# A change to a kernel

A Trainium2 kernel in raw Bass. Each change is traced through the code before it is run; then its result is given, and at the end why.

## The inputs

From the reference program:

~~~python
D_MODEL = 1024
BATCH = 1
SEQ = 256
DEPTH = 1
D_RNN = 1024
RNN_BLOCKS = 8
RNN_BLOCK_W = D_RNN // RNN_BLOCKS
CONV_W = 4
LRU_C = 8.0
N_HEADS = 8
HEAD_DIM = 128
D_ATTN = N_HEADS * HEAD_DIM
ROT_DIM = HEAD_DIM // 4
ROPE_THETA = 500000.0
DILATED_GROUPS = ((128, 1), (512, 4), (2048, 16))
NEG_INF = -1e30
IN_WIDTHS = (D_RNN, D_RNN, D_ATTN, D_ATTN, D_ATTN, D_ATTN, D_MODEL, D_MODEL)
D_IN = sum(IN_WIDTHS)
IN_SPLITS = [int(s) for s in np.cumsum(IN_WIDTHS)[:-1]]
NORM_EPS = 1e-6
DEPTH_2 = 2
PLE_DIM = 256
D_FF = 2816
EPS = 1e-6
ROPE_THETA_2 = 10000.0
RET_THETA = 10000.0
N_NORMS = 7
A_HEADS = 4
A_DK = 128
A_DV = 128
A_CHUNK = 64
B_Q_HEADS = 8
B_KV_HEADS = 2
B_HEAD_DIM = 64
B_WINDOW = 128
B_BLOCK = 128
C_HEADS = 4
C_DK = 256
C_DV = 512
C_CHUNK = 128
N_EVEN = (DEPTH_2 + 1) // 2
N_ODD = DEPTH_2 // 2
A_KW = A_HEADS * A_DK
A_VW = A_HEADS * A_DV
B_QW = B_Q_HEADS * B_HEAD_DIM
B_KW = B_KV_HEADS * B_HEAD_DIM
EVEN_IN = 2 * A_KW + 2 * A_VW + B_QW + 2 * B_KW
def setup_inputs(seed=0):
    out = dict(first_inputs(seed))
    for name, value in second_inputs(seed + 1).items():
        if name != "x":
            out[name + "_2"] = value
    return out
def setup_inputs(seed=0):
    import zlib
    import numpy as np
    out = dict(_drawn_inputs(seed))
    spreads = {}
    factors = {'g_norm': 8.0,
     'b_mod': 4.484,
     'b_gate': 27.388,
     'conv_b': 7.419,
     'b_a': 63.762,
     'b_x': 50.495,
     'hgrn_lb_2': 6.031}
    for name, (base, spread) in spreads.items():
        noise = np.random.default_rng([zlib.crc32(name.encode()), seed]).standard_normal(out[name].shape)
        drawn = base * np.exp(spread * noise) if base else spread * noise
        out[name] = __import__('jax').numpy.asarray(drawn.astype(out[name].dtype))
    for name, factor in factors.items():
        out[name] = (out[name] * factor).astype(out[name].dtype)
    return out
~~~

## The kernel

This version passes the check below. Parts that the changes do not touch are left out, as marked.

~~~python
import math
from contextlib import ExitStack
import numpy as np
import concourse.bass as bass
from concourse import mybir
from concourse.alu_op_type import AluOpType as ALU
F32 = mybir.dt.float32
F32R = mybir.dt.float32r
I32 = mybir.dt.int32
ACT = mybir.ActivationFunctionType
AX_X = mybir.AxisListType.X
P = 128
SEQ, D = 256, 1024
TOK = SEQ // P
KC = D // P
UNIT = 2048
RING = 4
BANK = 512
# ... lines 19 to 22 left out
CONV_W = 4
# ... lines 24 to 30 left out
B_HEADS, B_HD, B_KV = 8, 64, 2
C_HEADS, C_DK, C_DV = 4, 256, 512
FREQ1, FREQB, FREQC = ROT1 // 2, B_HD // 2, C_DK // 2
FREQS = FREQ1 + FREQB + FREQC
# ... lines 35 to 37 left out
N_MOD1, N_MOD2 = 8, 4
# ... lines 39 to 49 left out
SLOTS = 8 * 11
HEAD_SLOT = 38
CONV = ((11, 12, 13), (51, 52, 53))
# ... lines 53 to 59 stand in the diff
SWA_MIXES = (15, 17, 20, 22)
ODD_Q, ODD_K, ODD_G0, ODD_G1, ODD_V0, ODD_V1, ODD_O0, ODD_O1 = range(8)
# ... lines 62 to 65 left out
COL, _at = {}, 0
for _name, _n in (("c", 8), ("g_norm", 8), ("b_mod", 16), ("conv_w", 32), ("conv_b", 8), ("b_a", 8),
                  ("b_x", 8), ("lam", 8), ("lb", 8)):
# ... lines 69 to 74 stand in the diff
            return ctx.enter_context(nc.semaphore(name))
        base = [(nc.sbuf_usable_end - nc.sbuf_bytes_remaining + 31) // 32 * 32]
        def placed(name, shape, dtype, at):
            return nc.alloc_sbuf_tensor_at(name, shape, dtype, offset=at)
        def sb(name, shape, dtype=F32):
            at = base[0]
            base[0] += (4 * int(np.prod(shape[1:])) + 31) // 32 * 32
            assert base[0] <= nc.sbuf_usable_end, (name, base[0], nc.sbuf_usable_end)
            return placed(name, shape, dtype, at)
        raw = sb("raw", [P, RING, UNIT])
        whi = sb("whi", [P, RING, UNIT], F32R)
        wlo = sb("wlo", [P, RING, UNIT], F32R)
        mod_raw = placed("mod_raw", [P, N_MOD1, UNIT], F32, base[0] - 8 * RING * UNIT)
        h = sb("h", [P, TOK, D])
        xn = sb("xn", [P, TOK, D])
        feed_hi = sb("feed_hi", [P, KC, SEQ], F32R)
        feed_lo = sb("feed_lo", [P, KC, SEQ], F32R)
        g_at = base[0]
        gpre = sb("gpre", [P, D])
        gpost = sb("gpost", [P, D])
# ... lines 95 to 102 stand in the diff
        sp8 = sb("sp8", [P, KC])
        nsp8 = sb("nsp8", [P, KC])
# ... lines 105 to 111 stand in the diff
        pre_ms = sb("pre_ms", [P, TOK])
        pre_rs = sb("pre_rs", [P, TOK])
        ss = sb("ss", [P, 4])
        ms = sb("ms", [P, 4])
        rs = sb("rs", [P, 4])
# ... lines 117 to 122 left out
        nm = sb("nm", [P, HEADS, TOK])
        den = sb("den", [P, HEADS, TOK])
# ... lines 125 to 131 stand in the diff
        sink_b = sb("sink_b", [P, B_HEADS])
        onorm_a = sb("onorm_a", [P, P])
# ... lines 134 to 139 left out
        base[0] = pool_at
        qk_at = base[0]
        qT = sb("qT", [P, HEADS, SEQ])
        kT = sb("kT", [P, HEADS, SEQ])
        sgr = placed("sgr", [P, TOK, D], F32, qk_at)
        sga = placed("sga", [P, TOK, D], F32, qk_at + 4 * TOK * D)
# ... lines 146 to 152 stand in the diff
        mod_part = placed("mod_part", [P, 2 * D], F32, yat_at)
        sz_at = base[0]
        sz = sb("sz", [P, KC, SEQ])
        full = placed("full", [P, KC, SEQ], F32, sz_at)
# ... lines 157 to 174 left out
        ones = sb("ones", [P, P])
        base[0] = pool_at
# ... lines 177 to 183 left out
        base[0] = pool_at
        base[0] = pool_at + 4 * TOK * D
# ... lines 186 to 215 left out
        base[0] = pool_at
# ... lines 217 to 224 left out
        ropec_b = sb("ropec_b", [P, C_HEADS, 2, FREQC])
        acc = [ctx.enter_context(nc.psum_tensor(f"acc{t}", [P, 2 * BANK], F32)) for t in range(TOK)]
# ... lines 227 to 234 stand in the diff
        pre_loaded, post_loaded = sem("pre_loaded"), sem("post_loaded")
        ple_loaded = sem("ple_loaded")
        stored = sem("stored")
        hi_ready = sem("hi_ready")
        lo_ready = sem("lo_ready")
        unit_used = sem("unit_used")
# ... lines 241 to 248 stand in the diff
        turned = [sem(f"turned{i}") for i in range(2)]
        moved = [sem(f"moved{i}") for i in range(2)]
        fed_hi = sem("fed_hi")
        staged_act, staged_dve = sem("staged_act"), sem("staged_dve")
        ss_ready, rstd_ready = sem("ss_ready"), sem("rstd_ready")
# ... lines 254 to 258 left out
        c_ready, first_fed = sem("c_ready"), sem("first_fed")
# ... lines 260 to 285 left out
        ple_done, ple_out = sem("ple_done"), sem("ple_out")
        def lanes(t):
# ... lines 288 to 300 stand in the diff
        block = ctx.enter_context(nc.Block())
        @block.scalar
        def _(act):
            n = {"u": 0, "e": [0, 0], "first": 0, "used": 0, "tb": 0, "ss": 0, "h": 0, "ple": 0, "mix": 0, "pre": 0}
            def hi(times=1, it=None):
                for _ in range(times):
                    u = n["u"]
                    n["u"] += 1
                    if u >= U_TOTAL:
                        return
# ... lines 311 to 317 stand in the diff
            def sums(t, units=RING, it=None):
                n["e"][t] += 1
                if t == 0:
                    n["first"] += 1
                    act.wait_ge(first_sums, n["first"] if it is None else it + n["first"])
# ... lines 323 to 328 left out
            def square_sum(src, junk):
                i = n["ss"] % 4
                n["ss"] += 1
                act.activation(junk, src, ACT.Square, accum_out=ss[:, i:i + 1]).then_inc(ss_ready, 1)
# ... lines 333 to 337 left out
            def next_turn(it=None):
                b, k = n["tb"] % 2, n["tb"] // 2
                n["tb"] += 1
                act.wait_ge(turned[b], (0 if it is None else it) + (k + 1))
                return b
            def feed(dst, t, parts=2):
                for i in range(parts):
                    b = next_turn()
                    act.activation(dst[:, 4 * i:4 * i + 4, lanes(t)],
                                   turn[:, b, :].rearrange("p (c s) -> p c s", c=4), ACT.Copy).then_inc(fed_hi, 1)
            def after_h():
                n["h"] += 1
# ... lines 350 to 379 stand in the diff
                    act.activation(xn[:, t, :], acc[t][:, :], ACT.Copy).then_inc(acc_free[t], 1)
                elif g == G_V:
                    sums(t)
                    act.activation(v1[:, t, :], acc[t][:, :], ACT.Copy).then_inc(acc_free[t], 1)
                elif g in (G_XZ0, G_XZ1):
                    sums(t)
                    act.activation(xn[:, t, 0:BANK], acc[t][:, 0:BANK], ACT.Copy).then_inc(staged_act, 1)
                    act.activation(xn[:, t, BANK:D], acc[t][:, BANK:D], ACT.Silu).then_inc(acc_free[t], 1)
                elif g == G_ZA:
                    sums(t)
                    act.activation(yat[:, t, :], acc[t][:, :], ACT.Silu).then_inc(acc_free[t], 1)
                elif g in (G_GR, G_GA):
                    sums(t)
                    act.wait_ge(acc_free[t], n["e"][t])
                    dst = sgr if g == G_GR else sga
                    act.activation(dst[:, t, :], dst[:, t, :], ACT.Sigmoid).then_inc(gates_ready, 1)
# ... lines 396 to 431 left out
            def gates(half, which):
                for pair in range(2):
                    b = next_turn()
                    for c in range(2):
                        f = 4 * half + 2 * pair + c
                        col = COL["b_a" if which == 0 else "b_x"] + f
                        last = act.activation((rg if which == 0 else ig)[:, 2 * pair + c, :],
                                              turn[:, b, SEQ * c:SEQ * c + SEQ], ACT.Sigmoid,
                                              bias=cols[:, col:col + 1])
# ... lines 441 to 443 left out
                if which == 1:
# ... lines 445 to 448 left out
                    for c in range(4):
                        act.activation(xr[:, c, CONV_W - 1:], rg[:, c, :], ACT.Tanh,
                                       scale=sp8[:, 4 * half + c:4 * half + c + 1]).then_inc(tanh_done, 1)
                    act.wait_ge(tanh_done, 4 * half + 4)
                    for c in range(4):
                        act.activation(rg[:, c, :], rg[:, c, :], ACT.Exp,
                                       scale=nsp8[:, 4 * half + c:4 * half + c + 1]).then_inc(
# ... lines 456 to 461 left out
            def head_exp(i):
# ... lines 463 to 465 left out
                act.activation(s1[:, i % 2, P:], s1[:, i % 2, P:], ACT.Exp, bias=nm[:, i, 1:2],
                               accum_out=den[:, i, 1:2]).then_inc(probs_ready, 1)
            for s in range(SLOTS + 1):
# ... lines 469 to 475 stand in the diff
                if (s == 8 * G_WO + 5) or s == SLOTS:
                    after_h()
                    pre_square(0 if s < SLOTS else 1, v1[:, 0 if s < SLOTS else 1, :])
# ... lines 479 to 764 left out
            def odd():
# ... lines 766 to 791 left out
                for s in range(8 * ODD_O1 + 2):
# ... lines 793 to 808 left out
                    if s in ODD_TURNS:
                        n["tb"] += 1
                        b = next_turn()
                        act.activation((qcT if s < 15 else kcT)[:, 4:8, lanes(ODD_TURNS[s])],
                                       turn[:, b, :].rearrange("p (c s) -> p c s", c=4), ACT.Copy)\
                            .then_inc(moved[b], 1)
# ... lines 815 to 821 left out
            ffn(True, 1)
# ... lines 823 to 833 stand in the diff
            sp.dma_start(bgate[:, :], io["b_gate"].partition_broadcast(P)).then_inc(block1_loaded, 16)
            sp.dma_start(pos_row[:, :], io["pos_row"].partition_broadcast(P)).then_inc(block1_loaded, 16)
            with sp.Fori(0, U_GATE // RING - 1) as it:
                for j in range(RING):
                    wait_rest(sp, j, it)
                    sp.dma_start(raw[:, j, :], io["units"][bass.ds(it * RING + (N_MOD1 + RING + j), 1)][0])\
                        .then_inc(loaded[j], 16)
            for j in range(N_MOD2):
# ... lines 842 to 848 stand in the diff
                    wait_rest(sp, U_GATE + j, it)
                    sp.dma_start(raw[:, j, :], io["units"][bass.ds(it * RING + (raw_of(U_GATE) + RING + j), 1)][0])\
                        .then_inc(loaded[j], 16)
            for u in range(U_TOTAL // RING * RING, U_TOTAL):
                wait_rest(sp, u - RING)
                sp.dma_start(raw[:, u % RING, :], io["units"][raw_of(u)]).then_inc(loaded[u % RING], 16)
            stages = 1 + 2 * 4
            for t in range(TOK):
                for half in range(2):
                    part = slice(BANK * half, BANK * half + BANK)
                    sp.wait_ge(normed, 2 * (TOK * (stages - 1) + t) + half + 1)
                    sp.dma_start(io["out"][lanes(t), part], h[:, t, part]).then_inc(stored, 16)
            sp.wait_ge(stored, 16 * 2 * TOK)
# ... lines 862 to 945 left out
        def _(dve):
            n = {"u": 0, "e": [0, 0], "first": 0, "used": 0, "tb": 0, "fed": 0, "rs": 0, "step": 0, "silu": 0,
                 "h": 0, "ple": 0, "post": 0, "pre": 0, "aux": 0, "att": 0}
            def mark(ins):
                n["step"] += 1
                ins.then_inc(dve_step, 1)
            def settle():
                dve.wait_ge(dve_step, n["step"])
            def lo(times=1, it=None):
                for _ in range(times):
                    u = n["u"]
                    n["u"] += 1
                    if u >= U_TOTAL:
                        return
                    dve.wait_ge(hi_ready, u + 1 if it is None else it * RING + (u + 1))
                    dve.tensor_tensor(wlo[:, u % RING, :], raw[:, u % RING, :],
                                      whi[:, u % RING, :].bitcast(F32), ALU.subtract).then_inc(lo_ready, 1)
# ... lines 963 to 973 left out
            def next_turn(it=None):
                b, k = n["tb"] % 2, n["tb"] // 2
                n["tb"] += 1
                dve.wait_ge(turned[b], k + 1 if it is None else it + (k + 1))
                return b
# ... lines 979 to 992 left out
            def next_rstd():
                i = n["rs"] % 4
                n["rs"] += 1
                dve.wait_ge(rstd_ready, n["rs"])
                return rs[:, i:i + 1]
# ... lines 998 to 1011 left out
            def add_out(t, out, next_norm):
                r = next_rstd()
                for half in range(2):
                    ins = dve.scalar_tensor_tensor(h[:, t, halves[half]], out[:, halves[half]], r, h[:, t, halves[half]],
# ... lines 1016 to 1027 left out
            def rotate(t, heads, half, table, a, b, width):
# ... lines 1029 to 1033 left out
                mark(dve.scalar_tensor_tensor(b[:, :, 0, :], x[:, :, 1, :], -1.0,
                                              sin3.to_broadcast([P, heads, half]), ALU.mult, ALU.mult))
# ... lines 1036 to 1050 stand in the diff
                mark(dve.tensor_scalar(ang[:, t, FREQ1:], invf[:, FREQ1:], pos_f[:, TOK + t:TOK + t + 1], None,
                                       ALU.mult))
            settle()
            two_pi, parts = 2 * math.pi, []
            rest = two_pi
            for _ in range(3):
                scale = 2.0 ** (7 - math.floor(math.log2(rest)))
# ... lines 1058 to 1061 left out
            for table, shift in ((sin_t, 0.0), (cos_t, 0.25)):
# ... lines 1063 to 1066 left out
                src = ang
                for part in parts:
                    mark(dve.scalar_tensor_tensor(red[:, :, :], trn[:, :, :], -part, src[:, :, :], ALU.mult, ALU.add))
                    settle()
                    src = red
                if shift:
                    mark(dve.tensor_scalar(red[:, :, :], red[:, :, :], math.pi / 2, None, ALU.add))
                    settle()
# ... lines 1075 to 1137 stand in the diff
            settle()
            mark(dve.reciprocal(z, z))
# ... lines 1140 to 1218 left out
            def conv(half, tap):
                dve.wait_ge(conv_begun, 4 * half + 4)
                for c in range(4):
                    f = COL["conv_w"] + 8 * tap + 4 * half + c
                    ins = dve.scalar_tensor_tensor(xc[:, c, :], xr[:, c, tap:tap + SEQ], cols[:, f:f + 1],
# ... lines 1224 to 1284 left out
            for s in range(SLOTS + 1):
# ... lines 1286 to 1321 left out
                if s in MOD2_UNITS:
                    r = MOD2_UNITS.index(s)
                    dve.wait_ge(gate_bias, 16)
                    dve.wait_ge(loaded[r], 16 * (U_GATE // RING + 1))
                    for c in range(2):
                        ins = dve.scalar_tensor_tensor(gate_part[:, :], raw[:, r, D * c:D * c + D],
                                                       c_act[:, 2 * r + c:2 * r + c + 1], gate_part[:, :],
                                                       ALU.mult, ALU.add)
                        if c == 0:
                            mark(ins)
# ... lines 1332 to 1338 stand in the diff
                dve.wait_ge(ple_hi, layer + 1)
                dve.tensor_tensor(pT_lo[layer][:, :, :], pT[layer][:, :, :], pT_hi[layer][:, :, :].bitcast(F32), ALU.subtract)\
                    .then_inc(ple_lo, 1)
            def ffn(second, layer):
# ... lines 1343 to 1350 left out
                def hidden(g, t, count=4, it=None):
                    b = next_turn(it)
                    n["fed"] += 1
                    dve.wait_ge(fed_hi, n["fed"] if it is None else it * 2 + n["fed"])
                    at = slice(4 * g, 4 * g + count) if it is None else bass.ds(it * 4 + 4 * g, 4)
# ... lines 1356 to 1395 left out
            def embedding(layer):
# ... lines 1397 to 1401 left out
                def scaled(t, part, last):
                    dve.wait_ge(ple_mul, n["ple"])
                    ins = dve.tensor_tensor(pp[layer][:, t, part], xn[:, t, part], gpost[:, part], ALU.mult)
# ... lines 1405 to 1444 left out
            def even():
# ... lines 1446 to 1588 left out
                for t in range(TOK):
                    dve.wait_ge(rstdm_ready, t + 1)
                    for a in range(A_HEADS):
                        ins = dve.scalar_tensor_tensor(ymix[:, t, P * a:P * a + P], aux[:, t, P * a:P * a + P],
# ... lines 1593 to 1610 left out
            def odd():
# ... lines 1612 to 1621 left out
                def gate_out(k):
# ... lines 1623 to 1625 left out
                    for e in range(2):
                        y = sgc[:, t, 2 * pair + e, :]
                        ins = dve.scalar_tensor_tensor(y, aux[:, e, :], rsm[:, k, e:e + 1], y, ALU.mult, ALU.mult)
# ... lines 1629 to 1669 left out
        def _(pe):
# ... lines 1671 to 1679 left out
            def wide(u, i, t):
                s = u % RING
                for k in range(4):
                    c = 4 * (i % 2) + k
                    w = slice(BANK * k, BANK * k + BANK)
                    last = three(acc[t][:, BANK * (i // 2):BANK * (i // 2) + BANK], feed_hi[:, c, lanes(t)],
                                 feed_lo[:, c, lanes(t)], whi[:, s, w], wlo[:, s, w], c == 0, c == KC - 1)
                return last
# ... lines 1688 to 1703 left out
            def unit(u, t, it=None):
                if t == 0:
                    wait_rest(pe, u, it)
            def ends(ins, t, last):
                if t == 1:
                    ins.then_inc(unit_used, 1)
                elif last:
                    ins.then_inc(first_sums, 1)
            def turns(parts, it=None):
                b, k = n["tb"] % 2, n["tb"] // 2
                n["tb"] += 1
                if k:
                    pe.wait_ge(moved[b], k if it is None else it + k)
                for i, part in enumerate(parts):
                    last = pe.transpose(turn[:, b, P * i:P * i + P], part, ident[:, :])
                last.then_inc(turned[b], 1)
# ... lines 1720 to 1722 left out
            def feed_rows(rows, signal=None, name=None):
                if signal is not None:
                    n[name] += 1
                    pe.wait_ge(signal, n[name])
                turns(chunks(rows[:, 0:BANK]))
                turns(chunks(rows[:, BANK:D]))
# ... lines 1729 to 1748 left out
            def group_deep(count, xh, xl, chunk, first, last, hooks):
                u0 = n["u"]
                n["u"] += count
                for t in range(TOK):
                    if first:
                        ready(t)
                    for i in range(count):
                        if hooked(count, i, t) and hooks[t] is not None:
                            hooks[t]()
                        unit(u0 + i, t)
                        ins = deep(u0 + i, i, t, xh, xl, chunk + 2 * i, first and i == 0, last and i == count - 1)
# ... lines 1760 to 1785 stand in the diff
                    feed_rows(xn[:, t, :], staged_dve, "dve")
                    if g == G_K and t == 1:
                        keys_turned.append(n["tb"] // 2)
# ... lines 1789 to 1831 left out
            def head_mix(i):
# ... lines 1833 to 1838 left out
                v = slice(HD * i, HD * i + HD)
# ... lines 1840 to 1846 stand in the diff
                    head_scores(a)
# ... lines 1848 to 1854 left out
                if s in GATE_R or s in GATE_I:
                    which = 0 if s in GATE_R else 1
                    gates((GATE_R, GATE_I)[which].index(s), which)
                if k == 1 and 1 <= a <= HEADS:
# ... lines 1859 to 1877 stand in the diff
                ends(ins, t, i == 3)
            n["u"] = RING * (G_WO + 1)
            def ffn(second, layer):
# ... lines 1881 to 1896 left out
                rows = h if second else xn
# ... lines 1898 to 2162 left out
def wide_units(w):
    t = w.shape[1] // BANK
    return w.reshape(2, 4, P, t, BANK).transpose(3, 0, 2, 1, 4).reshape(2 * t, P, UNIT)
# ... lines 2166 to 2169 left out
def constants():
# ... lines 2171 to 2188 left out
    invf = np.concatenate([500000.0 ** (-np.arange(0, ROT1, 2) / ROT1), 10000.0 ** (-np.arange(0, B_HD, 2) / B_HD),
                           10000.0 ** -steps.astype(np.float64)])[None]
    f32 = np.float32
    return {"ident": np.eye(P, dtype=f32), "bias1": tiles(bias1), "bias_b": tiles(bias_b),
            "mask_a": np.ascontiguousarray(mask_a, f32), "reset_a": reset,
            "decay": np.ascontiguousarray(decay, f32), "invf": invf.astype(f32)}
def kernel(**inputs):
# ... lines 2196 to 2198 left out
    def by_feature(x):
        return x.reshape(-1, P).T
    w_in = a["w_in"][0].reshape(D, 8, D)
    x_r, z_r, q, k, v, z_a, g_r, g_a = (w_in[:, i] for i in range(8))
    half = [slice(0, BANK), slice(BANK, D)]
    first = [x_r[:, half[0]], z_r[:, half[0]], q, k, v, z_a]
# ... lines 2205 to 2211 stand in the diff
    swa_q = even_in[:, 4 * kw:5 * kw].reshape(D, B_KV, B_HEADS // B_KV, B_HD).transpose(0, 2, 1, 3).reshape(D, kw)
    even_kv = even_in[:, 5 * kw:].reshape(KC, P, 256).transpose(1, 0, 2).reshape(1, P, UNIT)
    even_units = [deep_units(a["ple_w_proj_2"][0]), wide_units(swa_q), even_kv]
# ... lines 2215 to 2228 left out
    units = np.concatenate(units)
    assert units.shape == (R_TOTAL, P, UNIT), units.shape
# ... lines 2231 to 2241 stand in the diff
    arrays["b_gate"] = a["b_gate"]
    arrays["b_mod_gate"] = a["b_mod"][:, 2 * D:]
    arrays["norm_g"] = a["norm_g_2"]
# ... lines 2245 to 2249 left out
    arrays = {name: np.ascontiguousarray(y) for name, y in arrays.items()}
    nc = bacc.Bacc("TRN2", target_bir_lowering=False, num_devices=1, dynamic_dma_scratch_size=1024)
    io = {name: nc.dram_tensor(f"in_{name}", y.shape, mybir.dt.from_np(y.dtype), kind="ExternalInput").ap()
          for name, y in arrays.items()}
# ... lines 2254 to 2257 left out
~~~

## The check

Each version is built for the chip and then run in the instruction-level simulator with its race detector on. The run must end, and the outputs must be finite and agree with the reference within bounds. A version can fail by a data race, a semaphore race, a deadlock, NaN or inf, wrong values, a read of memory that it has not written, or a refusal by the build. The simulator fills memory that was never written with NaN and refuses most reads of bytes that still belong to an earlier tile.

## Change 1, to the kernel above

~~~diff
--- before.py
+++ after.py
@@ -53,7 +53,9 @@
 GATE_R, GATE_I = (17, 57), (19, 59)
 RECURRENCE, MULT, SCAN = (23, 64), (24, 65), (26, 67)
 MOD2_SLOT, MOD2_UNITS, GATEB_SLOT = 30, (33, 34, 35, 36), 74
-MOD_PE = (0, 1)
+FIRST_ORDER = ((0, 0), (0, 1), (1, 0), (1, 1), (2, 0), (3, 0), (2, 1), (3, 1))
+MOD_PE = ((0, 2), (0,))
+MOD_DVE = ((1, 3, 4, 5, 6, 7), (1, 2, 3, 4, 5, 6, 7))
 EVEN_TURNS = ("q0 k0 q1 k1 f0 g0 p0 p4 p1 p5 f1 g1 p2 p6 p3 p7 s0 s1 h0 h1").split()
 SWA_SCORES = (11, 13, 15, 17)
 SWA_TURNS = (14, 16, 19, 21)
@@ -69,6 +71,7 @@
     COL[_name] = _at
     _at += _n
 N_COLS = _at
+SETUP = N_COLS + 8 + FREQS + P
 def build(nc, io):
     with ExitStack() as ctx:
         def sem(name):
@@ -95,8 +98,6 @@
         bgate = placed("bgate", [P, 2 * D], F32, g_at)
         sin_t = sb("sin_t", [P, TOK, FREQS])
         cos_t = sb("cos_t", [P, TOK, FREQS])
-        ident = sb("ident", [P, P])
-        cols = sb("cols", [P, N_COLS])
         c_act = sb("c_act", [P, KC])
         mod = sb("mod", [P, 16])
         scale_g = sb("scale_g", [P, KC])
@@ -105,7 +106,6 @@
         lb = sb("lb", [P, A_HEADS])
         om_lb = sb("om_lb", [P, A_HEADS])
         lb_m1 = sb("lb_m1", [P, A_HEADS])
-        pos_i = sb("pos_i", [P, 4], I32)
         pos_f = sb("pos_f", [P, 4])
         mhalf = sb("mhalf", [P, A_HEADS])
         pre_ss = sb("pre_ss", [P, TOK])
@@ -125,7 +125,14 @@
         esink = sb("esink", [P, HEADS, TOK])
         rden = sb("rden", [P, HEADS, TOK])
         tiny = sb("tiny", [P, 10, KC])
+        setup_at = base[0]
+        cols = sb("cols", [P, N_COLS])
+        pos_i = sb("pos_i", [P, 8], I32)
+        ident = sb("ident", [P, P])
         const_at = base[0]
+        setup = placed("setup", [P, SETUP], F32, setup_at)
+        invf = placed("invf", [P, FREQS], F32, const_at)
+        assert const_at - setup_at == 4 * (SETUP - FREQS)
         bias_b = sb("bias_b", [P, 3 * P])
         mask_a = sb("mask_a", [P, 3 * P])
         reset_a = sb("reset_a", [P, SEQ])
@@ -146,7 +153,7 @@
         ang = placed("ang", [P, TOK, FREQS], F32, qk_at)
         trn = placed("trn", [P, TOK, FREQS], F32, qk_at + 4 * TOK * FREQS)
         red = placed("red", [P, TOK, FREQS], F32, qk_at + 8 * TOK * FREQS)
-        invf = placed("invf", [P, FREQS], F32, qk_at + 12 * TOK * FREQS)
+        mod_more = placed("mod_more", [P, 2, UNIT], F32, base[0] - 4 * TOK * D)
         v1 = sb("v1", [P, TOK, D])
         yat_at = base[0]
         yat = sb("yat", [P, TOK, D])
@@ -227,8 +234,7 @@
         turn = ctx.enter_context(nc.psum_tensor("turn", [P, 2, BANK], F32))
         aux = ctx.enter_context(nc.psum_tensor("aux", [P, 2, BANK], F32))
         setup_loaded = sem("setup_loaded")
-        cols_loaded, ident_loaded = sem("cols_loaded"), sem("ident_loaded")
-        x_loaded = sem("x_loaded")
+        x_loaded = [sem(f"x_loaded{t}") for t in range(TOK)]
         block1_loaded = sem("block1_loaded")
         loaded = [sem(f"loaded{i}") for i in range(RING)]
         even_loaded, odd_loaded = sem("even_loaded"), sem("odd_loaded")
@@ -241,8 +247,12 @@
         mod_used = sem("mod_used")
         mod_loaded = [sem(f"mod_loaded{r}") for r in range(N_MOD1)]
         mod_columns = sem("mod_columns")
-        mods_ready = sem("mods_ready")
+        shift_part, scale_part = sem("shift_part"), sem("scale_part")
+        columns_read = sem("columns_read")
         mod_summed = sem("mod_summed")
+        mod_done = sem("mod_done")
+        x_staged = sem("x_staged")
+        first_full = sem("first_full")
         first_sums = sem("first_sums")
         mix_ready = sem("mix_ready")
         acc_free = [sem(f"acc_free{t}") for t in range(TOK)]
@@ -288,13 +298,18 @@
             return slice(P * t, P * t + P)
         def wait_rest(engine, u, it=None):
             engine.wait_ge(lo_ready, u + 1 if it is None else it * RING + (u + 1))
-        def mod_count(r):
-            return sum(k not in MOD_PE for k in range(r + 1))
-        def wait_mod(engine, r):
-            if r in MOD_PE:
-                engine.wait_ge(mod_columns, MOD_PE.index(r) + 1)
-            else:
-                engine.wait_ge(mod_used, mod_count(r))
+        def mod_source(half, r):
+            pair, part = r // 2, slice(D * (r % 2), D * (r % 2) + D)
+            if half == 0:
+                return mod_raw[:, pair, part]
+            return mod_raw[:, RING + 2 + pair, part] if pair < 2 else mod_more[:, pair - 2, part]
+        def by_kind(ap, half):
+            return ap.rearrange("p (s f) -> p s f", s=2)[:, :, 4 * half:4 * half + 4]
+        def mod_count(half, r):
+            return half * len(MOD_DVE[0]) + MOD_DVE[half].index(r) + 1
+        MODS_USED = len(MOD_DVE[0]) + len(MOD_DVE[1])
+        def wait_gate_used(engine, r):
+            engine.wait_ge(mod_used, MODS_USED + r + 1)
         def chunks(ap, n=4):
             return [ap[:, P * i:P * i + P] for i in range(n)]
         gates_at = []
@@ -311,7 +326,8 @@
                     more = 0 if it is None else it
                     act.wait_ge(loaded[u % RING], more * 16 + 16 * (loads_of(u) // RING + 1))
                     if u < RING:
-                        wait_mod(act, u)
+                        act.wait_ge(mod_columns, min(u + 1, 2))
+                        act.wait_ge(mod_used, mod_count(0, 2 * u + 1))
                     else:
                         act.wait_ge(unit_used, more * RING + (u - RING + 1))
                     act.activation(whi[:, u % RING, :], raw[:, u % RING, :], ACT.Copy).then_inc(hi_ready, 1)
@@ -350,30 +366,42 @@
                 act.wait_ge(h_ready, n["h"])
             def load_gains(dst, src, signal):
                 act.dma_start(dst[:, :], src.partition_broadcast(P)).then_inc(signal, 16)
-            act.dma_start(pos_i[:, :], io["pos_cols"]).then_inc(setup_loaded, 16)
-            act.dma_start(invf[:, :], io["invf"].partition_broadcast(P)).then_inc(setup_loaded, 16)
-            act.dma_start(ident[:, :], io["ident"]).then_inc(ident_loaded, 16)
-            act.wait_ge(cols_loaded, 16)
+            def first_rows(t):
+                act.wait_ge(rstd_ready, t + 1)
+                act.activation(xn[:, t, :], h[:, t, :], ACT.Copy, scale=rs[:, t:t + 1]).then_inc(x_staged, 1)
+            def first_feed(half, t):
+                b = next_turn()
+                act.wait_ge(mod_done, half + 1)
+                for c in range(4):
+                    f = 4 * half + c
+                    act.activation(full[:, f, lanes(t)], turn[:, b, P * c:P * c + P], ACT.Identity,
+                                   bias=mod[:, f:f + 1], scale=scale_g[:, f:f + 1])\
+                        .then_inc(moved[b] if c == 3 else first_full, 1)
+                act.wait_ge(first_full, 3 * (2 * half + t + 1))
+                act.wait_ge(moved[b], half + 1)
+                part = (slice(None), slice(4 * half, 4 * half + 4), lanes(t))
+                act.activation(feed_hi[part], full[part], ACT.Copy).then_inc(fed_hi, 1)
+            act.wait_ge(setup_loaded, 16)
             act.activation(c_act[:, :], cols[:, COL["c"]:COL["c"] + KC], ACT.Silu).then_inc(c_ready, 1)
-            act.wait_ge(x_loaded, 16)
-            for t in range(TOK):
-                square_sum(h[:, t, :], xn[:, t, :])
+            act.wait_ge(x_loaded[0], 16)
+            square_sum(h[:, 0, :], xn[:, 0, :])
             act.wait_ge(lam_abs, 1)
             act.activation(tiny[:, 2, :], tiny[:, 1, :], ACT.Exp, scale=-1.0).then_inc(lam_exp, 1)
+            first_rows(0)
             act.wait_ge(lam_abs, 2)
             act.activation(lb[:, :], tiny[:, 9, 0:A_HEADS], ACT.Sigmoid).then_inc(lb_ready, 1)
             act.wait_ge(angles_ready, 1)
             act.activation(sin_t[:, :, :], sin_t[:, :, :], ACT.Sin).then_inc(tables_ready, 1)
             act.activation(cos_t[:, :, :], cos_t[:, :, :], ACT.Sin).then_inc(tables_ready, 1)
-            hi(RING - 1)
-            for t in range(TOK):
-                if t:
-                    hi()
-                for i in range(2):
-                    b = next_turn()
-                    act.wait_ge(moved[b], (n["tb"] - 1) // 2 + 1)
-                    act.activation(feed_hi[:, 4 * i:4 * i + 4, lanes(t)], full[:, 4 * i:4 * i + 4, lanes(t)],
-                                   ACT.Copy).then_inc(fed_hi, 1)
+            act.wait_ge(x_loaded[1], 16)
+            square_sum(h[:, 1, :], xn[:, 1, :])
+            first_rows(1)
+            hi()
+            first_feed(0, 0)
+            first_feed(0, 1)
+            hi(3)
+            first_feed(1, 0)
+            first_feed(1, 1)
             def block1_sums(g, t):
                 if g in (G_Q, G_K):
                     sums(t)
@@ -469,7 +497,7 @@
                 g, j = s // 8, s % 8
                 if j == 0 and s:
                     block1_sums(g - 1, 1)
-                if j == 4:
+                if j == (4 if g else 6):
                     block1_sums(g, 0)
                 if j in (5, 6, 7) or (j == 0 and s):
                     hi()
@@ -823,11 +851,18 @@
             embedding(1)
         @block.sync
         def _(sp):
-            sp.dma_start(cols[:, :], io["cols"]).then_inc(cols_loaded, 16)
-            sp.dma_start(h[:, :, :], io["x"].rearrange("(t p) d -> p t d", p=P)).then_inc(x_loaded, 16)
-            for r in range(N_MOD1):
-                sp.dma_start(mod_raw[:, r, :], io["units"][r]).then_inc(mod_loaded[r], 16)
-            for j in range(RING):
+            sp.dma_start(setup[:, :], io["setup"]).then_inc(setup_loaded, 16)
+            sp.dma_start(h[:, 0, :], io["x"][lanes(0), :]).then_inc(x_loaded[0], 16)
+            for pair in range(4):
+                sp.dma_start(mod_raw[:, pair, :], io["units"][pair]).then_inc(mod_loaded[pair], 16)
+            sp.dma_start(h[:, 1, :], io["x"][lanes(1), :]).then_inc(x_loaded[1], 16)
+            sp.dma_start(raw[:, 0, :], io["units"][N_MOD1]).then_inc(loaded[0], 16)
+            sp.dma_start(mod_raw[:, RING + 2, :], io["units"][4]).then_inc(mod_loaded[4], 16)
+            sp.dma_start(raw[:, 1, :], io["units"][N_MOD1 + 1]).then_inc(loaded[1], 16)
+            sp.dma_start(mod_raw[:, RING + 3, :], io["units"][5]).then_inc(mod_loaded[5], 16)
+            for pair in (2, 3):
+                sp.dma_start(mod_more[:, pair - 2, :], io["units"][4 + pair]).then_inc(mod_loaded[4 + pair], 16)
+            for j in (2, 3):
                 sp.dma_start(raw[:, j, :], io["units"][N_MOD1 + j]).then_inc(loaded[j], 16)
             sp.dma_start(w_ax[:, :, :, :, :], io["w_ax"]).then_inc(block1_loaded, 16)
             sp.dma_start(bias1[:, :], io["bias1"]).then_inc(block1_loaded, 16)
@@ -842,7 +877,7 @@
                 wait_rest(sp, U_GATE - RING + j)
                 sp.dma_start(raw[:, j, :], io["units"][N_MOD1 + U_GATE + j]).then_inc(loaded[j], 16)
             for j in range(RING):
-                wait_mod(sp, N_MOD1 + j)
+                wait_gate_used(sp, j)
                 sp.dma_start(raw[:, j, :], io["units"][raw_of(U_GATE) + j]).then_inc(loaded[j], 16)
             with sp.Fori(0, U_TOTAL // RING - U_GATE // RING - 1) as it:
                 for j in range(RING):
@@ -1036,15 +1071,14 @@
                 mark(dve.tensor_tensor(b[:, :, 1, :], x[:, :, 0, :], sin3.to_broadcast([P, heads, half]), ALU.mult))
                 settle()
                 dve.tensor_tensor(x, a[:, :, :, :], b[:, :, :, :], ALU.add).then_inc(staged_dve, 1)
-            dve.wait_ge(cols_loaded, 16)
+            dve.wait_ge(setup_loaded, 16)
             lam = cols[:, COL["lam"]:COL["lam"] + KC]
             mark(dve.tensor_scalar(tiny[:, 0, :], lam, -1.0, None, ALU.mult))
             settle()
             dve.tensor_tensor(tiny[:, 1, :], tiny[:, 0, :], lam, ALU.max).then_inc(lam_abs, 1)
             dve.tensor_tensor(tiny[:, 9, 0:A_HEADS], cols[:, COL["lb"]:COL["lb"] + A_HEADS],
                               cols[:, COL["lb"] + A_HEADS:COL["lb"] + 2 * A_HEADS], ALU.subtract).then_inc(lam_abs, 1)
-            dve.wait_ge(setup_loaded, 16 * 2)
-            mark(dve.tensor_copy(pos_f[:, :], pos_i[:, :]))
+            mark(dve.tensor_copy(pos_f[:, :], pos_i[:, 0:4]))
             settle()
             for t in range(TOK):
                 mark(dve.tensor_scalar(ang[:, t, ROPE1], invf[:, ROPE1], pos_f[:, t:t + 1], None, ALU.mult))
@@ -1075,63 +1109,70 @@
                 mark(dve.tensor_scalar(table[:, :, :], red[:, :, :], 3.1415925, -3.1415925, ALU.min, ALU.max))
                 settle()
             dve.memset(tiny[:, 4, :], 0.0).then_inc(angles_ready, 1)
-            for t in range(TOK):
-                r = next_rstd()
-                dve.tensor_scalar(xn[:, t, :], h[:, t, :], r, None, ALU.mult).then_inc(staged_dve, 1)
-            dve.wait_ge(c_ready, 1)
-            for r in range(len(MOD_PE), N_MOD1):
-                dve.wait_ge(mod_loaded[r], 16)
-                if r == len(MOD_PE):
-                    dve.tensor_scalar(mod_part[:, :], mod_raw[:, r, :], c_act[:, r:r + 1], None, ALU.mult)\
-                        .then_inc(mod_used, 1)
-                elif r < N_MOD1 - 1:
-                    dve.scalar_tensor_tensor(mod_part[:, :], mod_raw[:, r, :], c_act[:, r:r + 1], mod_part[:, :],
-                                             ALU.mult, ALU.add).then_inc(mod_used, 1)
-                else:
-                    for part, signal in ((slice(0, D), mods_ready), (slice(D, 2 * D), mod_used)):
-                        dve.scalar_tensor_tensor(mod_part[:, part], mod_raw[:, r, part], c_act[:, r:r + 1],
-                                                 mod_part[:, part], ALU.mult, ALU.add).then_inc(signal, 1)
-                if r < N_MOD1 - 1:
-                    dve.wait_ge(mod_used, mod_count(r))
-            dve.wait_ge(mod_columns, len(MOD_PE))
-            mark(dve.tensor_tensor(mod[:, :], aux[:, 0, 0:2 * KC], cols[:, COL["b_mod"]:COL["b_mod"] + 2 * KC], ALU.add))
-            settle()
-            mark(dve.tensor_tensor(mod[:, :], aux[:, 0, 2 * KC:4 * KC], mod[:, :], ALU.add))
-            settle()
-            dve.wait_ge(mods_ready, 1)
-            dve.wait_ge(mod_used, mod_count(N_MOD1 - 1))
-            lo(2)
-            dve.wait_ge(mod_summed, 1)
-            mark(dve.tensor_tensor(mod[:, :], aux[:, 1, 0:2 * KC], mod[:, :], ALU.add))
-            settle()
-            mark(dve.scalar_tensor_tensor(scale_g[:, :], mod[:, KC:2 * KC], 1.0,
-                                          cols[:, COL["g_norm"]:COL["g_norm"] + KC], ALU.add, ALU.mult))
-            settle()
-            def modulated(t, b, i, part):
-                for c in part:
-                    f = 4 * i + c
-                    ins = dve.tensor_scalar(full[:, f, lanes(t)], turn[:, b, P * c:P * c + P],
-                                            scale_g[:, f:f + 1], mod[:, f:f + 1], ALU.mult, ALU.add)
-                    if c < 3:
+            n["rs"] += TOK
+            def mod_products(half, rows):
+                dst, kinds = mod_part[:, D * half:D * half + D], ((0, BANK), (BANK, D))
+                for r in rows:
+                    dve.wait_ge(mod_loaded[4 * half + r // 2], 16)
+                    src, c = mod_source(half, r), c_act[:, r:r + 1]
+                    if r == MOD_DVE[half][0]:
+                        dve.tensor_scalar(dst, src, c, None, ALU.mult).then_inc(mod_used, 1)
+                    elif r < KC - 1:
+                        dve.scalar_tensor_tensor(dst, src, c, dst, ALU.mult, ALU.add).then_inc(mod_used, 1)
+                    else:
+                        for (a, b), signal in zip(kinds, (shift_part, mod_used)):
+                            dve.scalar_tensor_tensor(dst[:, a:b], src[:, a:b], c, dst[:, a:b], ALU.mult, ALU.add)\
+                                .then_inc(signal, 1)
+                    if r < KC - 1:
+                        dve.wait_ge(mod_used, mod_count(half, r))
+            def mod_begun(half):
+                seen = len(MOD_PE[0]) * half
+                dve.wait_ge(mod_columns, seen + len(MOD_PE[half]))
+                before = by_kind(cols[:, COL["b_mod"]:COL["b_mod"] + 2 * KC], half)
+                for i in range(len(MOD_PE[half])):
+                    at = 2 * KC * half + KC * i
+                    ins = dve.tensor_tensor(by_kind(mod[:, :], half),
+                                            aux[:, 0, at:at + KC].rearrange("p (s f) -> p s f", s=2), before, ALU.add)
+                    before = by_kind(mod[:, :], half)
+                    if i < len(MOD_PE[half]) - 1:
                         mark(ins)
-                        if c == 2:
-                            settle()
+                        settle()
                     else:
-                        ins.then_inc(moved[b], 1)
-            def first_rest(t, i):
+                        ins.then_inc(columns_read, 1)
+                dve.wait_ge(columns_read, half + 1)
+            def mod_ended(half):
+                dve.wait_ge(mod_summed, half + 1)
+                mark(dve.tensor_tensor(by_kind(mod[:, :], half),
+                                       aux[:, 1, KC * half:KC * half + KC].rearrange("p (s f) -> p s f", s=2),
+                                       by_kind(mod[:, :], half), ALU.add))
+                settle()
+                part = slice(4 * half, 4 * half + 4)
+                dve.scalar_tensor_tensor(scale_g[:, part], mod[:, KC + 4 * half:KC + 4 * half + 4], 1.0,
+                                         cols[:, COL["g_norm"] + 4 * half:COL["g_norm"] + 4 * half + 4],
+                                         ALU.add, ALU.mult).then_inc(mod_done, 1)
+            def first_rest(half, t):
+                n["tb"] += 1
                 n["fed"] += 1
                 dve.wait_ge(fed_hi, n["fed"])
-                part = (slice(None), slice(4 * i, 4 * i + 4), lanes(t))
+                part = (slice(None), slice(4 * half, 4 * half + 4), lanes(t))
                 dve.tensor_tensor(feed_lo[part], full[part], feed_hi[part].bitcast(F32), ALU.subtract)\
                     .then_inc(first_fed, 1)
-            for t in range(TOK):
-                modulated(t, next_turn(), 0, range(4))
-                b = next_turn()
-                modulated(t, b, 1, range(2))
-                first_rest(t, 0)
-                modulated(t, b, 1, range(2, 4))
-                first_rest(t, 1)
-                lo()
+            dve.wait_ge(c_ready, 1)
+            mod_products(0, MOD_DVE[0])
+            mod_begun(0)
+            mod_ended(0)
+            lo()
+            first_rest(0, 0)
+            first_rest(0, 1)
+            mod_products(1, MOD_DVE[1])
+            mod_begun(1)
+            lo()
+            mod_ended(1)
+            dve.wait_ge(mod_used, MODS_USED)
+            lo()
+            first_rest(1, 0)
+            lo()
+            first_rest(1, 1)
             dve.wait_ge(lam_exp, 1)
             e, z, z2, q = (tiny[:, k, :] for k in (2, 5, 6, 7))
             mark(dve.tensor_scalar(z, e, 2.0, None, ALU.add))
@@ -1332,7 +1373,7 @@
                             settle()
                         else:
                             ins.then_inc(mod_used, 1)
-                            dve.wait_ge(mod_used, mod_count(N_MOD1 + r))
+                            wait_gate_used(dve, r)
                 if s == SLOTS - 1:
                     feed(feed_lo, feed_hi, 0)
             def embed(layer):
@@ -1760,26 +1801,59 @@
                         ends(ins, t, last and i == count - 1)
                     if t == 0 and hooks[2] is not None:
                         hooks[2]()
-            pe.wait_ge(ident_loaded, 16)
+            def mod_column(half, i):
+                r = MOD_PE[half][i]
+                pe.wait_ge(mod_loaded[4 * half + r // 2], 16)
+                for f in range(KC):
+                    at = 2 * KC * half + KC * i + f
+                    last = pe.matmul(aux[:, 0, at:at + 1], mod_source(half, r)[:, P * f:P * f + P], c_act[:, r:r + 1],
+                                     start=True, stop=True)
+                last.then_inc(mod_columns, 1)
+            def mod_sums(half):
+                pe.wait_ge(shift_part, half + 1)
+                for f in range(KC):
+                    if f == KC // 2:
+                        pe.wait_ge(mod_used, mod_count(half, KC - 1))
+                    at = KC * half + f
+                    last = pe.matmul(aux[:, 1, at:at + 1], mod_part[:, D * half + P * f:D * half + P * f + P],
+                                     ones[:, 0:1], start=True, stop=True)
+                last.then_inc(mod_summed, 1)
+            def first_turns(half, t):
+                pe.wait_ge(x_staged, t + 1)
+                turns(chunks(xn[:, t, BANK * half:BANK * half + BANK]))
+            def wide_part(u, i, t, rest):
+                s = u % RING
+                for k in range(4):
+                    c = 4 * (i % 2) + k
+                    w, out = slice(BANK * k, BANK * k + BANK), acc[t][:, BANK * (i // 2):BANK * (i // 2) + BANK]
+                    if rest:
+                        last = pe.matmul(out, feed_hi[:, c, lanes(t)], wlo[:, s, w], start=False, stop=False)
+                    else:
+                        pe.matmul(out, feed_hi[:, c, lanes(t)], whi[:, s, w], start=(c == 0), stop=False)
+                        last = pe.matmul(out, feed_lo[:, c, lanes(t)], whi[:, s, w], start=False, stop=False)
+                return last
             pe.wait_ge(pads_ready, 1)
             pe.wait_ge(c_ready, 1)
-            for i, r in enumerate(MOD_PE):
-                pe.wait_ge(mod_loaded[r], 16)
-                for f in range(2 * KC):
-                    at = 2 * KC * i + f
-                    last = pe.matmul(aux[:, 0, at:at + 1], mod_raw[:, r, P * f:P * f + P], c_act[:, r:r + 1],
-                                     start=True, stop=True)
-                last.then_inc(mod_columns, 1)
-                if i == 0:
-                    feed_rows(xn[:, 0, :], staged_dve, "dve")
-            for f in range(2 * KC):
-                if f == 0:
-                    pe.wait_ge(mods_ready, 1)
-                if f == KC:
-                    pe.wait_ge(mod_used, mod_count(N_MOD1 - 1))
-                last = pe.matmul(aux[:, 1, f:f + 1], mod_part[:, P * f:P * f + P], ones[:, 0:1], start=True, stop=True)
-            last.then_inc(mod_summed, 1)
-            feed_rows(xn[:, 1, :], staged_dve, "dve")
+            mod_column(0, 0)
+            mod_column(0, 1)
+            first_turns(0, 0)
+            mod_sums(0)
+            first_turns(0, 1)
+            pe.wait_ge(columns_read, 1)
+            mod_column(1, 0)
+            for t in range(TOK):
+                pe.wait_ge(first_fed, t + 1)
+                unit(0, t)
+                ends(wide(0, 0, t), t, False)
+            for t in range(TOK):
+                first_turns(1, t)
+            pe.wait_ge(hi_ready, 2)
+            for t in range(TOK):
+                wide_part(1, 2, t, False)
+            mod_sums(1)
+            pe.wait_ge(lo_ready, 2)
+            for t in range(TOK):
+                ends(wide_part(1, 2, t, True), t, False)
             keys_turned = []
             def block1_turns(g, t):
                 if g in (G_Q, G_K):
@@ -1840,7 +1914,8 @@
                 pe.matmul(aux[:, 0, 3 * P:], pt1[:, 0:P], v1[:, 0, v], start=True, stop=True)
                 pe.matmul(aux[:, 1, 3 * P:], pt1[:, P:2 * P], v1[:, 0, v], start=True, stop=False)
                 pe.matmul(aux[:, 1, 3 * P:], pt1[:, 2 * P:], v1[:, 1, v], start=False, stop=True).then_inc(mixed, 1)
-            for s in range(SLOTS):
+            n["e"] = [1, 1]
+            for s in range(4, SLOTS):
                 g, t, i = s // 8, s // 4 % 2, s % 4
                 a, k = (s - HEAD_SLOT) // 2, (s - HEAD_SLOT) % 2
                 if k == 0 and 0 <= a < HEADS:
@@ -1859,19 +1934,24 @@
                     head_mix(a - 1)
                 if s == GATEB_SLOT:
                     pe.wait_ge(mixed_read, HEADS)
-                    pe.wait_ge(mod_used, mod_count(N_MOD1 + N_MOD2 - 1))
+                    wait_gate_used(pe, N_MOD2 - 1)
                     for b in range(2):
                         last = pe.matmul(aux[:, b, :], ones[:, :], gate_part[:, BANK * b:BANK * b + BANK],
                                          start=True, stop=True)
                     last.then_inc(gateb_ready, 1)
+                if g == 0:
+                    u, t = FIRST_ORDER[s]
+                    if u == 2:
+                        pe.wait_ge(first_fed, TOK + t + 1)
+                    unit(u, t)
+                    ends(wide(u, 2 * (u % 2) + 1, t), t, u == 3)
+                    continue
                 if i == 0:
                     ready(t)
                     if g == G_OR:
                         pe.wait_ge(rnn_fed, t + 1)
                     elif g > G_GA:
                         all_moved()
-                if g == 0 and i < 2:
-                    pe.wait_ge(first_fed, 2 * t + i + 1)
                 u = RING * g + i
                 unit(u, t)
                 ins = wide(u, i, t) if g <= G_GA else deep(u, i, t, feed_hi, feed_lo, 2 * i, i == 0, i == 3)
@@ -2205,7 +2285,9 @@
     second = [x_r[:, half[1]], z_r[:, half[1]], g_r, g_a]
     w_mod = a["w_mod"][0]
     even_in = a["even_w_in_2"][0]
-    units = [w_mod[:, 0:2 * D].reshape(-1, P, UNIT)] + [wide_units(w) for w in first]
+    mods = w_mod[:, 0:2 * D].reshape(4, 2, P, 2, 2, BANK).transpose(4, 0, 2, 1, 3, 5).reshape(N_MOD1, P, UNIT)
+    opening = wide_units(np.concatenate(first[0:2], axis=1))[[0, 2, 1, 3]]
+    units = [mods, opening] + [wide_units(w) for w in first[2:]]
     units += [deep_units(w_mod[:, 2 * D:])] + [wide_units(w) for w in second]
     units += [deep_units(w) for w in (a["w_out_attn"][0], a["w_out_rnn"][0], a["w_o"][0])]
     kw = A_HEADS * P
@@ -2231,11 +2313,13 @@
     arrays = dict(constants())
     arrays["units"] = units
     arrays["x"] = a["x"][0]
-    arrays["cols"] = np.ascontiguousarray(np.concatenate(
+    columns = np.concatenate(
         [by_feature(y) for y in (a["c"][0], a["g_norm"][0], a["b_mod"][0, 0:2 * D], a["conv_w"][0], a["conv_b"][0],
-                                 a["b_a"][0], a["b_x"][0], a["lam"][0], a["hgrn_lb_2"])], axis=1))
-    arrays["pos_cols"] = np.ascontiguousarray(np.concatenate(
-        [by_feature(a["positions"][0]), by_feature(a["positions_2"][0])], axis=1))
+                                 a["b_a"][0], a["b_x"][0], a["lam"][0], a["hgrn_lb_2"])], axis=1)
+    places = [by_feature(y.astype(np.int32)) for y in (a["positions"][0], a["positions_2"][0])]
+    places = np.ascontiguousarray(np.concatenate(places + places, axis=1)).view(np.float32)
+    spread = np.broadcast_to(arrays.pop("invf"), (P, FREQS))
+    arrays["setup"] = np.ascontiguousarray(np.concatenate([columns, places, arrays.pop("ident"), spread], axis=1))
     arrays["pos_row"] = a["positions"]
     arrays["w_ax"] = np.ascontiguousarray(np.stack([a["w_a"][0], a["w_x"][0]])
                                           .reshape(2, 2, 4, P, P).transpose(3, 1, 0, 2, 4))
~~~

### Trace

1. The diff, hunk by hunk.
   - Constants: `FIRST_ORDER`, `MOD_PE`, `MOD_DVE` and `SETUP`.
   - SBUF: `cols`, `pos_i`, `ident` become adjacent under one `setup` view; `invf` moves to `const_at` over `bias_b`; `mod_more` is placed around the end of `kT`.
   - Semaphores: `x_loaded` is split in two; `shift_part`, `scale_part`, `columns_read`, `mod_done`, `x_staged`, `first_full` are new; `cols_loaded`, `ident_loaded`, `mods_ready` go.
   - Helpers: `mod_source`, `by_kind`, `mod_count(half, r)`, `wait_gate_used`.
   - ACT: `hi` waits, `first_rows`, `first_feed`, the first `block1_sums` slot.
   - SP: load order.
   - DVE: modulation in two halves.
   - PE: split opening group, slots from 4, `FIRST_ORDER`.
   - Host: `mods`, `opening`, `setup`.

2. Does the packed setup line up? `N_COLS` = 8+8+16+32+8+8+8+8+8 = 104. FREQS = 16+32+128 = 176, taking the 16 from `ROT_DIM` 32. SETUP = 104+8+176+128 = 416. In bytes, `cols` 416, `pos_i` 32 and `ident` 512 are all multiples of 32 and sum to 960 = 4*(416-176), so the assert holds. The host concatenates columns, places, ident, spread in that order. `places + places` gives 8 columns, and `pos_i[:, 0:4]` reads the first four as I32. The layout agrees.

3. Who orders the readers of `setup`? ACT and DVE wait `setup_loaded` 16. PE lost `ident_loaded`, but waits `c_ready` 1, which ACT raises after `setup_loaded`. `invf` shares bytes with `bias_b`, and the DMA that fills `bias_b` is left out, as is any other tensor at `const_at`. No conflict can be shown from printed lines.

4. Is `mod_more` on free bytes? It runs from `base[0] - 8192` for 16384 bytes, over `kT` (8192) and `v1` (8192). `ang`, `trn`, `red` end at 3*1408 = 4224 bytes, inside `qT`. The printed `v1` writer is at G_V, after group 0's sums. Those need `first_fed` 4, raised after DVE's `dve.wait_ge(mod_used, MODS_USED)`. The reads are finished by then.

5. The weight aliases. `mod_raw` begins 65536 bytes below the end of `wlo`, so indices 0..3 are `whi` slots and 4..7 `wlo` slots. Half 0 sits in `whi`.
   - `hi` u=0 waits `mod_columns` 1, `mod_used` 1: rows 0 and 1.
   - u=1: 2 and 2, rows 2 and 3.
   - u=2: 4; u=3: 6, row 7's second part.

   Half 1 pairs 0, 1 sit in `wlo` slots 2, 3. `lo` for u=0, 1 writes slots 0, 1, which hold nothing. `lo` for u=2 follows `mod_columns` 3 (in `mod_begun(1)`) and `mod_used` 13. Every reader is closed off.

6. Counts of `mod_used`: half 0 gives 6, half 1 gives 7, so MODS_USED = 13, and gate r waits 14+r. Row 7 adds one to `shift_part` and one to `mod_used`. `scale_part` is never used, which harms nothing.

7. Host weight order. `reshape(4,2,P,2,2,BANK).transpose(4,0,2,1,3,5)` gives half, pair, partition, sub-row, kind, column. `mod_source(half, r)` therefore yields 512 shift then 512 scale columns for row block r, matching `c_act[:, r]`. PE's f 0..3 are shift, 4..7 scale; `by_kind` picks `mod` 0..3 and 8..11, then 4..7 and 12..15. `opening` [0,2,1,3] puts u0 = (bank 0, c 0-3), u1 = (bank 1, c 0-3), u2 = (bank 0, c 4-7), u3 = (bank 1, c 4-7). The calls use i = 0, 2, 1, 3, which agree.

8. PSUM. Column products use `aux` bank 0 at 0..7, 8..15, then 16..23. `mod_column(1, 0)` waits `columns_read` 1, after DVE's bank 0 reads. Sums use bank 1; `mod_sums(1)` waits `shift_part` 2, which DVE issues after its settled bank 1 read. Could `start=True` destroy a partial sum? The Trainium skill's PSUM page says it clears bits over the whole bank, not data; these columns never accumulate. In `acc`, each bank gets its start at c == 0 only, and `wide_part(..., True)` adds `feed_hi`·`wlo` without a start. The three products are complete.

9. The turn ring. PE turns (0,0), (0,1), (1,0), (1,1) on banks 0, 1, 0, 1, and ACT's calls follow the same order. `first_full` waits are 3, 6, 9, 12; `moved[b]` waits are 1, 1, 2, 2. DVE adds 4 to its `tb`. `fed_hi` and `first_fed` remain 4 each. ACT's own read of `full` waits both signals, so no same-engine hazard stays open. `staged_dve` loses two increments and PE loses the two `feed_rows` that consumed them.

10. New operands. `first_rows` uses Copy with `scale=rs[:, t:t+1]`. The Trainium skill's ScalarE page takes scale and bias as per-partition pointers, so both new activations fit. `xn` is written as junk by the square, then by `first_rows`, ordered through `rstd_ready`. Its producer is left out; one signal per square is needed, since `first_rows(0)` waits 1 before the second square is issued. The existing `next_rstd` counts one per statistic.

11. Is there a wait cycle? DVE's first half needs PE's columns and sums. PE needs `x_staged` 1, which ACT gives after `lam_abs` 1, early on DVE. ACT then needs `angles_ready`, before any modulation on DVE. `first_feed(0, 1)` needs PE's turn after `mod_sums(0)`. `hi(3)` precedes `first_feed(1, 0)`. PE's wait on `hi_ready` 2 is met by that, then `mod_sums(1)` by DVE's products, and `lo_ready` 2 by DVE's `lo()` before `mod_ended(1)`. No cycle appears.

12. Slots 4 to 7 run (2,0), (3,0), (2,1), (3,1). `first_sums` rises at slot 5; ACT reads at s = 6, after the slot 5 `hi` with `unit_used` 1. Slot 6 raises `unit_used` to 3 and slot 7 to 4, so ACT's later `hi` calls are met in order. The turn calls at 1848-1854 are left out; a group 0 turn before slot 5's matmul would hang, one at slot 6 or later does not. `n["e"] = [1, 1]` stands for the two skipped `ready` calls, whose body is also left out. `lo` still totals 4, and so does `hi`.

13. Weighing: no printed line produces a fault. The riskiest new access is the load of half 1 into `wlo` slots 2 and 3 and `mod_more`, closed by `dve.wait_ge(mod_used, MODS_USED)` with `mod_columns` 3. What remains open is unseen: the first writer of `bias_b`, the per-square rstd and the slot of the first turn. The version is expected to pass.

Verdict before the run: it passes the check (chance of passing: 76 in 100).

### Result

The version read memory that it had not written, or went out of bounds.

~~~text
RuntimeError: Attempt to read data for sbuf tensor cols_89 (id: 46) accessed memory that's potentially conflicting with
  - setup_92 (line 81, 
~~~

## Trying a fix

The message, cut after `(line 81, `, names `cols_89` as the tensor read and `setup_92` as the conflicting one; 46 is the id of `cols`. SP's single DMA `sp.dma_start(setup[:, :], io["setup"])` writes the bytes through `setup`, so they belong to that allocation. ACT and DVE wait for `setup_loaded`, then read them through `cols`, a separate allocation on the same bytes. Arrival order and layout are right, but the owner is wrong. The added placement of `setup` over the other names set this off; `pos_i`, `ident` and `invf` carry the same slip. A repair must make writer and readers one tensor while keeping one load. Views of `setup` do that; four separate DMAs would undo the packing. Other printed overlays, such as `mod_raw`, `mod_more` and `full`, are written and read under their own names.

~~~diff
--- before.py
+++ after.py
@@ -127,10 +127,11 @@
         tiny = sb("tiny", [P, 10, KC])
         setup_at = base[0]
-        cols = sb("cols", [P, N_COLS])
-        pos_i = sb("pos_i", [P, 8], I32)
-        ident = sb("ident", [P, P])
+        base[0] += 4 * (N_COLS + 8 + P)
         const_at = base[0]
         setup = placed("setup", [P, SETUP], F32, setup_at)
-        invf = placed("invf", [P, FREQS], F32, const_at)
+        cols = setup[:, 0:N_COLS]
+        pos_i = setup[:, N_COLS:N_COLS + 4].bitcast(I32)
+        ident = setup[:, N_COLS + 8:N_COLS + 8 + P]
+        invf = setup[:, N_COLS + 8 + P:SETUP]
         assert const_at - setup_at == 4 * (SETUP - FREQS)
         bias_b = sb("bias_b", [P, 3 * P])
@@ -1079,5 +1080,5 @@
             dve.tensor_tensor(tiny[:, 9, 0:A_HEADS], cols[:, COL["lb"]:COL["lb"] + A_HEADS],
                               cols[:, COL["lb"] + A_HEADS:COL["lb"] + 2 * A_HEADS], ALU.subtract).then_inc(lam_abs, 1)
-            mark(dve.tensor_copy(pos_f[:, :], pos_i[:, 0:4]))
+            mark(dve.tensor_copy(pos_f[:, :], pos_i))
             settle()
             for t in range(TOK):
~~~

All four names become views of the tensor that the DMA writes, so the refused read has a matching owner. The reserved space stays 4*(104+8+128) = 960 bytes, and the assert still compares it with `SETUP`. Risks are slicing a view again, which `chunks` already does, and `bitcast(I32)`, where only `bitcast(F32)` is printed. The unseen load of `bias_b` over the `invf` bytes, or a later fault that this early stop hid, weighs more. Chance of passing: 80 in 100.

The patched version passed the check.

The run confirms that one owner for writer and readers passes, and that `bitcast(I32)` and slicing a view again build. The patch adds no wait and gives up no overlap: the program does the same as before on the same bytes, so it only quiets the check (not run on a chip). `pos_i` shrinks to the four columns that are read. The views were not tested one by one.

## Why change 1 failed

The deciding rule, from the account under "The check" and the message of the run, is that most reads of bytes that still belong to another tensor are refused, the read of `cols` here among them; equal addresses and right values do not lift it. Before the change `cols`, `pos_i`, `ident` and `invf` each had a load under its own name. A chip would very likely be unharmed: byte offsets 0, 416, 448 and 960 match the host's concatenation, and `setup_loaded` orders the reads. Not run on a chip.

The trace in hindsight. Step 3 failed. It opened with "Who orders the readers of `setup`?" and answered that from the semaphores alone; its closing "No conflict can be shown from printed lines" was false. Step 2 had already shown that the bytes agree ("The layout agrees"), and matching bytes were then taken as enough for a legal read. Neither step asked under which name the bytes had been written.

The printed code answers that: the diff removes `sp.dma_start(cols[:, :], io["cols"])` and the ACT loads of `pos_i`, `invf` and `ident`, and puts only a write to `setup` in their place. Four tensors were left with readers and no printed writer.

Step 13's "no printed line produces a fault" was false for the same reason: the `setup` lines and the reads of `cols` are printed. It named the half 1 loads into `wlo` slots and `mod_more` as riskiest, but those are written and read under one name. Its doubt over `bias_b` was not the cause: the patched version keeps `setup` reaching 704 bytes past `const_at` and passes.

To carry over. When a change merges several loads into one tensor placed over others at the same addresses, check that each reader uses the tensor that the load wrote, or a slice or bitcast of it; matching offsets and a satisfied semaphore do not make a read under another tensor's name acceptable to this simulator.
